# A change to a kernel

A Trainium2 kernel in raw Bass. Each change is traced through the code before it is run; then its result is given, and at the end why.

## The inputs

From the reference program:

~~~python
D_MODEL = 1024
BATCH = 1
SEQ = 512
DEPTH = 2
HEAD_DIM = 64
D_MIX = D_MODEL
D_FF = 2816
PLE_DIM = 256
ROPE_THETA = 10000.0
LN_EPS = 1e-5
RMS_EPS = 1e-6
NEG_INF = -1e30
LOG_FLOOR = 1e-30
ATTN_QBLK = 128
NSA_WIDTH = D_MIX // 4
NSA_HEADS = NSA_WIDTH // HEAD_DIM
NSA_KV = 1
CMP_LEN = 32
CMP_STRIDE = 16
CMP_HID = 256
SEL_BLOCK = 64
SEL_TOPN = 16
SEL_FORCE = 1e4
NSA_WINDOW = 512
NSA_QBLK = SEL_BLOCK
SWA_WIDTH = D_MIX // 4
SWA_HEADS = SWA_WIDTH // HEAD_DIM
SWA_KV = 2
SWA_WINDOW = 128
HGRN_WIDTH = D_MIX // 2
HGRN_HEADS = 4
HGRN_DIM = HGRN_WIDTH // HGRN_HEADS
HGRN_CHUNK = 64
N_IN = (NSA_WIDTH + 6 * NSA_KV * HEAD_DIM + 3 * NSA_HEADS
        + SWA_WIDTH + 2 * SWA_KV * HEAD_DIM + 4 * HGRN_WIDTH)
kernel_name = 'hybrid_nsa_swa_hgrn2_macaron_deepnorm'
_drawn_inputs = setup_inputs
def setup_inputs(seed: int = 0) -> dict:
    key = jax.random.key(seed)
    ks = jax.random.split(key, 20)
    f32 = jnp.float32
    beta = (8.0 * DEPTH) ** -0.25
    def nrm(k, shape, scale):
        return jax.random.normal(k, shape, f32) * scale
    return {
        'x': nrm(ks[0], (BATCH, SEQ, D_MODEL), 1.0),
        'p': nrm(ks[1], (DEPTH, BATCH, SEQ, PLE_DIM), 1.0),
        'ln_g': 1.0 + nrm(ks[2], (DEPTH, 3, D_MODEL), 0.02),
        'ln_b': nrm(ks[3], (DEPTH, 3, D_MODEL), 0.02),
        'ffn_w_gu': nrm(ks[4], (DEPTH, 2, D_MODEL, 2 * D_FF), D_MODEL ** -0.5),
        'ffn_w_down': nrm(ks[5], (DEPTH, 2, D_FF, D_MODEL), beta * D_FF ** -0.5),
        'w_in': nrm(ks[6], (DEPTH, D_MODEL, N_IN), D_MODEL ** -0.5),
        'w_out': nrm(ks[7], (DEPTH, D_MIX, D_MODEL), beta * D_MIX ** -0.5),
        'cmp_pos': nrm(ks[8], (DEPTH, CMP_LEN, HEAD_DIM), 0.1),
        'cmp_k_w1': nrm(ks[9], (DEPTH, CMP_LEN * HEAD_DIM, CMP_HID), (CMP_LEN * HEAD_DIM) ** -0.5),
        'cmp_k_w2': nrm(ks[10], (DEPTH, CMP_HID, HEAD_DIM), CMP_HID ** -0.5),
        'cmp_v_w1': nrm(ks[11], (DEPTH, CMP_LEN * HEAD_DIM, CMP_HID), (CMP_LEN * HEAD_DIM) ** -0.5),
        'cmp_v_w2': nrm(ks[12], (DEPTH, CMP_HID, HEAD_DIM), CMP_HID ** -0.5),
        'swa_sinks': nrm(ks[13], (DEPTH, SWA_HEADS), 0.5),
        'hgrn_lb_raw': nrm(ks[14], (DEPTH, HGRN_WIDTH), 0.1),
        'hgrn_norm_g': 1.0 + nrm(ks[15], (DEPTH, HGRN_WIDTH), 0.02),
        'ple_w': nrm(ks[16], (DEPTH, PLE_DIM, D_MODEL), beta * PLE_DIM ** -0.5),
        'ple_gate_w': nrm(ks[17], (DEPTH, D_MODEL, D_MODEL), D_MODEL ** -0.5),
        'ple_gate_b': nrm(ks[18], (DEPTH, D_MODEL), 0.02),
    }
def setup_inputs(seed=0):
    import zlib
    import numpy as np
    out = dict(_drawn_inputs(seed))
    spreads = {}
    factors = {'cmp_pos': 7.947,
     'cmp_k_w1': 4.628,
     'cmp_k_w2': 4.836,
     'swa_sinks': 8.0,
     'hgrn_lb_raw': 4.548,
     'hgrn_norm_g': 8.0,
     'ple_gate_b': 8.0}
    for name, (base, spread) in spreads.items():
        noise = np.random.default_rng([zlib.crc32(name.encode()), seed]).standard_normal(out[name].shape)
        drawn = base * np.exp(spread * noise) if base else spread * noise
        out[name] = __import__('jax').numpy.asarray(drawn.astype(out[name].dtype))
    for name, factor in factors.items():
        out[name] = (out[name] * factor).astype(out[name].dtype)
    return out
~~~

## The kernel

This version passes the check below. Parts that the changes do not touch are left out, as marked.

~~~python
from contextlib import ExitStack
import numpy as np
import concourse.bass as bass
from concourse import mybir
F32 = mybir.dt.float32
F32R = mybir.dt.float32r
ALU = mybir.AluOpType
ACT = mybir.ActivationFunctionType
AX = mybir.AxisListType
P = 128
D_MODEL, SEQ, DEPTH, D_FF, PLE_DIM = 1024, 512, 2, 2816, 256
HEAD_DIM, NSA_HEADS, SWA_HEADS, HGRN_HEADS = 64, 4, 4, 4
CMP_LEN, CMP_STRIDE, CMP_HID = 32, 16, 256
N_CMP = (SEQ - CMP_LEN) // CMP_STRIDE + 1
DT = D_MODEL // P
FT = D_FF // P
QT = SEQ // P
PT_ = PLE_DIM // P
KT = DT
# ... lines 20 to 25 left out
RAW, SPLIT = 3, 4
SBUF_BEGIN, SBUF_END = 16512, 229344
LEVELS, FINE = 7, 4
T_Q, T_CMP, T_KK, T_VV, T_GATE, T_SQ, T_SK, T_SV, T_HQ, T_HF, T_HI, T_HG = 0, 2, 3, 4, 5, 6, 8, 9, 10, 14, 18, 22
# ... lines 30 to 61 left out
def build(nc, x, p, ln_g, ln_b, ffn_w_gu, ffn_w_down, w_in, w_out, cmp_pos, cmp_k_w1, cmp_k_w2, cmp_v_w1,
          cmp_v_w2, swa_sinks, hgrn_lb_raw, hgrn_norm_g, ple_w, ple_gate_w, ple_gate_b, consts_d, rope_d, out):
    with ExitStack() as whole:
# ... lines 65 to 70 left out
        ps = whole.enter_context(nc.psum_tensor("banks", [P, 8, 512], F32))
        low = [SBUF_BEGIN]
        ident = place(low, "ident", [P, P])
        mean_w = place(low, "mean_w", [P, P])
        mask_r = place(low, "mask_r", [P, C_HG - C_MASK], F32R)
        ident_r = place(low, "ident_r", [P, P], F32R)
        hgp = place(low, "hgp", [P, DEPTH, 3, HGRN_HEADS])
        gbh = place(low, "gbh", [P, DEPTH * DT])
        sinks = place(low, "sinks", [P, DEPTH * SWA_HEADS])
        high = [SBUF_END - 4 * (3 * DT * SEQ + 2 * SEQ + P)]
        low[0] += (high[0] - low[0]) % (4 * P)
        raw = place(low, "w_raw", [P, RAW, KT, P])
        whi = place(low, "w_hi", [P, SPLIT, KT, P], F32R)
        wlo = place(low, "w_lo", [P, SPLIT, KT, P], F32R)
        STAGE_END = high[0]
        xhi = place(high, "xhi", [P, DT, SEQ], F32R)
        xT = place(high, "xT", [P, DT, SEQ])
        par = place(high, "par", [P, P])
        xsum = place(high, "xsum", [P, SEQ])
        shift = place(high, "shift", [P, SEQ])
        xlo = place(high, "xlo", [P, DT, SEQ], F32R)
        PG, PB, PGB, PNG, PLB = 0, 24 * DEPTH, 48 * DEPTH, 56 * DEPTH, 60 * DEPTH
        SIZE = {"y_raw": (2, 4, 2), "y_ok": (DT - 1, DT, DT - 1), "m0_mm": 1, "squared": (DT - 1, DT, DT - 1), "sq_used": DT - 1, "acc": DT - 2,
                "mean_mm": (2, 1, 2), "sq_mm": (2, 1, 2), "d2_out": (2, 1, 2), "v_out": (2, 1, 2), "r_out": (2, 1, 2),
                "scaled": (0, DT, 0), "affine": (0, DT, 0), "x_hi": (DT, 0, DT, 0), "x_lo": (DT, 0, DT, 0),
# ... lines 96 to 102 stand in the diff
                "ms_out": 4, "rs_act": 4, "o_done": 4, "pos_turned": 1, "pos_out": 1, "blk_zero": 1, "blk_done": 2,
                "rope_swap": 24, "rope_step": 6, "rope_out": 6, "swapped": 4,
                "sv_turned": 1, "sv_out": 1, "gate_turned": 1, "gates_in": 1, "hg_gated": 4, "hg_hi": 4, "hg_lo": 4,
                "cmp_mm": 8, "hid_act": 1, "hid_dve": 1, "hid_turned": 1, "hid_out": 1, "vc_zero": 1, "kc_mm": 1, "kc_out": 6,
                "sc_ready": 1, "sc_sub": 1, "sc_exp": 1, "pc_done": 1, "pct_ready": 1, "pct_out": 1,
                "half_done": DT, "s_ready": 24, "nb_ready": 24, "exp_done": 24, "p_norm": 24, "pt_ready": 24,
# ... lines 109 to 115 stand in the diff
            size = SIZE[name]
            if isinstance(size, int):
                return sems[name], size * i + n
            return sems[name], (i // len(size)) * sum(size) + sum(size[:i % len(size)]) + n
        steps = {"dve": 0, "act": 0}
        def then(eng, which, ins):
            ins.then_inc(sems[f"{which}_step"], 1)
            steps[which] += 1
            eng.wait_ge(sems[f"{which}_step"], steps[which])
        def piece_of(w, layer, k0, kt, c0, n=P):
            return w[layer].rearrange("(t p) n -> p t n", p=P)[:, k0:k0 + kt, c0:c0 + n]
        stream, split_at, first_of, cmp_at = [], [], {}, {}
        def add(src, kt, n=P, split=True, cmp=None):
# ... lines 129 to 133 left out
        for layer in range(DEPTH):
            for half in range(2):
                first_of["ffn", layer, half] = len(split_at)
# ... lines 137 to 170 left out
        def load_piece(sp, c):
            src, kt, n, _n, of_cmp = stream[c]
            if c >= RAW:
                _s, _k, _w, before, cmp = stream[c - RAW]
                if cmp is None:
                    sp.wait_ge(sems["lo_done"], before + 1)
# ... lines 177 to 188 left out
        def load_until(sp, state, c):
            while state[0] < min(c, len(stream)):
                load_piece(sp, state[0])
                state[0] += 1
        def split_hi(act, n):
            if n >= TOTAL:
                return
            c = split_at[n]
            act.wait_ge(raw_in[c % RAW], arrived(c))
            if n >= SPLIT:
                act.wait_ge(sems["mm_done"], n - SPLIT + 1)
            act.activation(part_view(whi, n), raw_view(c).rearrange("p k n -> p (k n)"), ACT.Copy).then_inc(sems["hi_done"], 1)
        def split_lo(dve, n):
            if n >= TOTAL:
                return
            dve.wait_ge(sems["hi_done"], n + 1)
            dve.tensor_tensor(part_view(wlo, n), raw_view(split_at[n]).rearrange("p k n -> p (k n)"), part_view(whi, n),
                              ALU.subtract).then_inc(sems["lo_done"], 1)
        def ahead(s):
            return (4, 5) if s == 3 else (6, 7) if s == 4 else (s + 3,)
        def three(pe, bank, w_hi, w_lo, x_hi, x_lo, first, last):
            pe.matmul(bank, w_hi, x_hi, start=first, stop=False)
            pe.matmul(bank, w_hi, x_lo, start=False, stop=False)
            return pe.matmul(bank, w_lo, x_hi, start=False, stop=last)
        def multiply(pe, n, bank, hi, lo, first=True, last=True, ks=None, ready=None, finish=True):
            kt = stream[split_at[n]][1]
            ks = range(kt) if ks is None else ks
            pe.wait_ge(sems["lo_done"], n + 1)
            slot = n % SPLIT
# ... lines 218 to 222 left out
            if finish:
                mm.then_inc(sems["mm_done"], 1)
        def multiply_first(pe, n, banks, version):
            for u in range(3):
                pe.wait_ge(sems["lo_done"], n + u + 1)
            for k in range(DT + 1):
                if k < DT:
                    pe.wait_ge(*upto("x_hi", version, k + 1))
                    for u in range(3):
                        slot = (n + u) % SPLIT
                        pe.matmul(ps[:, banks[u], :], whi[:, slot, k, :], xhi[:, k, :], start=(k == 0), stop=False)
                        pe.matmul(ps[:, banks[u], :], wlo[:, slot, k, :], xhi[:, k, :], start=False, stop=False)
                if k:
                    pe.wait_ge(*upto("x_lo", version, k))
                    for u in range(3):
                        slot = (n + u) % SPLIT
                        mm = pe.matmul(ps[:, banks[u], :], whi[:, slot, k - 1, :], xlo[:, k - 1, :], start=False, stop=(k == DT))
                        if k == DT:
                            mm.then_inc(sems["mm_done"], 1)
        HALVES = (slice(0, SEQ // 2), slice(SEQ // 2, SEQ))
        def multiply_halves(pe, n, banks, f, behind):
            for h, cols in enumerate(HALVES):
                x_hi, x_lo = ("x_hi_a", "x_hi_b")[h], ("x_lo_a", "x_lo_b")[h]
                for k in range(DT + 1):
                    if k < DT:
                        pe.wait_ge(*upto(x_hi, f, k + 1))
                        for u in range(3):
                            if h == 0 and k == 0:
                                pe.wait_ge(sems["lo_done"], n + u + 1)
                            slot, to = (n + u) % SPLIT, ps[:, banks[u], cols]
                            pe.matmul(to, whi[:, slot, k, :], xhi[:, k, cols], start=(k == 0), stop=False)
                            pe.matmul(to, wlo[:, slot, k, :], xhi[:, k, cols], start=False, stop=False)
                    if k:
                        pe.wait_ge(*upto(x_lo, f, k))
                        for u in range(3):
                            slot = (n + u) % SPLIT
                            mm = pe.matmul(ps[:, banks[u], cols], whi[:, slot, k - 1, :], xlo[:, k - 1, cols], start=False, stop=(k == DT))
                            if h == 1 and k == DT:
                                mm.then_inc(sems["mm_done"], 1)
# ... lines 262 to 279 left out
        def norm_act(act, i, version, between):
# ... lines 281 to 285 left out
            act.activation(shift[:], shift[:], ACT.Exp, scale=-0.5).then_inc(sems["r_out"], 1)
            for j in range(DT):
# ... lines 288 to 290 left out
                act.activation(xhi[:, j, :], xT[:, j, :], ACT.Identity, bias=b, scale=g).then_inc(sems["x_hi"], 1)
                act.activation(xT[:, j, :], xT[:, j, :], ACT.Identity, bias=b, scale=g).then_inc(sems["affine"], 1)
                if j == 4:
                    between()
        def x_low(dve, i, version, j):
            dve.wait_ge(*upto("affine", i, j + 1))
            dve.wait_ge(*upto("x_hi", version, j + 1))
            dve.tensor_tensor(xlo[:, j, :], xT[:, j, :], xhi[:, j, :], ALU.subtract).then_inc(sems["x_lo"], 1)
        def norm_dve(dve, i, version, eps, between=None):
# ... lines 300 to 309 left out
            dve.scalar_tensor_tensor(out=t, in0=ps[:, 7, :], scalar=eps, in1=r, op0=ALU.add, op1=ALU.subtract).then_inc(sems["v_out"], 1)
# ... lines 311 to 315 left out
            for j in range(DT):
                if j > 1:
                    dve.wait_ge(sems["dve_step"], centred[j])
                dve.tensor_tensor(xT[:, j, :], xT[:, j, :], t, ALU.mult).then_inc(sems["scaled"], 1)
# ... lines 320 to 326 left out
        def stats_act(act, i, h):
            cols, bank = HALVES[h], (6, 7)[h]
            act.wait_ge(*upto("mean_mm", i, h + 1))
            act.activation(shift[:, cols], ps[:, bank, cols], ACT.Square).then_inc(sems["d2_out"], 1)
        def root_act(act, i, h):
            cols = HALVES[h]
            act.wait_ge(*upto("v_out", i, h + 1))
            then(act, "act", act.activation(shift[:, cols], xsum[:, cols], ACT.Ln))
            act.activation(shift[:, cols], shift[:, cols], ACT.Exp, scale=-0.5).then_inc(sems["r_out"], 1)
        def tile_act(act, f, i, h, j):
            layer, which, cols = i // 3, i % 3, HALVES[h]
            scaled, x_hi, affine = (("scaled_a", "x_hi_a", "affine_a"), ("scaled_b", "x_hi_b", "affine_b"))[h]
# ... lines 339 to 341 left out
            act.activation(xhi[:, j, cols], xT[:, j, cols], ACT.Identity, bias=b, scale=g).then_inc(sems[x_hi], 1)
            act.activation(xT[:, j, cols], xT[:, j, cols], ACT.Identity, bias=b, scale=g).then_inc(sems[affine], 1)
        def variance_dve(dve, i, h, bank):
            cols = HALVES[h]
# ... lines 346 to 348 left out
            dve.scalar_tensor_tensor(out=xsum[:, cols], in0=ps[:, bank, cols], scalar=4.0 * LN_EPS, in1=shift[:, cols],
                                     op0=ALU.add, op1=ALU.subtract).then_inc(sems["v_out"], 1)
# ... lines 351 to 356 left out
        def centre_dve(dve, h, j):
            cols = HALVES[h]
            dve.tensor_tensor(xT[:, j, cols], xT[:, j, cols], ps[:, (6, 7)[h], cols], ALU.subtract).then_inc(sems["dve_step"], 1)
            steps["dve"] += 1
            return steps["dve"]
        def scale_dve(dve, h, j, centred):
            cols = HALVES[h]
            dve.wait_ge(sems["dve_step"], centred)
            dve.tensor_tensor(xT[:, j, cols], xT[:, j, cols], xsum[:, cols], ALU.mult).then_inc(sems[("scaled_a", "scaled_b")[h]], 1)
        def low_dve(dve, f, h, j):
            cols = HALVES[h]
            affine, x_hi, x_lo = (("affine_a", "x_hi_a", "x_lo_a"), ("affine_b", "x_hi_b", "x_lo_b"))[h]
            dve.wait_ge(*upto(affine, f, j + 1))
            dve.wait_ge(*upto(x_hi, f, j + 1))
            dve.tensor_tensor(xlo[:, j, cols], xT[:, j, cols], xhi[:, j, cols], ALU.subtract).then_inc(sems[x_lo], 1)
        at_f = [low[0]]
        hhi = place(at_f, "hhi", [P, FT, SEQ], F32R)
        hlo = place(at_f, "hlo", [P, FT, SEQ], F32R)
        gate = place(at_f, "gate", [P, 2, SEQ])
        prod = place(at_f, "prod", [P, 2, SEQ])
        sqsum = place(at_f, "sqsum", [P, SEQ])
        phi = place(at_f, "phi", [P, PT_, SEQ], F32R)
        plo = place(at_f, "plo", [P, PT_, SEQ], F32R)
        assert at_f[0] <= STAGE_END
        sq_f = [prod[:, 0, :], prod[:, 1, :]]
        pin = gate[:, :, :].rearrange("p a (b n) -> p (a b) n", n=PLE_DIM)
        UP = 2 * FT
        def ffn_of(layer, half):
# ... lines 385 to 391 stand in the diff
                slot = (last + part) % SPLIT
                for k in ks:
                    mm = three(pe, ps[:, bank, cols], whi[:, slot, k, :], wlo[:, slot, k, :], hhi[:, k0 + k, cols], hlo[:, k0 + k, cols],
                               k0 + k == 0, k0 + k == FT - 1)
                return mm
            for s in range(3, UP):
                q, u = s // 2, s % 2
                if q >= 2:
                    pe.wait_ge(*upto("h_done", f, q - 1))
                multiply(pe, n0 + s, 2 * (q % 2) + u, lambda k: xhi[:, k, :], lambda k: xlo[:, k, :])
            for j in range(DT - 1):
                for part, (k0, kt) in enumerate(DOWN):
# ... lines 404 to 413 left out
                    if (j, part) == (3, 0) and half:
                        pe.wait_ge(*upto("p_in", layer, 16 * QT))
                        for k in range(PT_):
                            for t in range(QT):
                                mm = pe.transpose(ps[:, 2 + k, t * P:(t + 1) * P], pin[:, t, k * P:(k + 1) * P], ident[:])
                            mm.then_inc(sems["p_turned"], 1)
            (a_, b_), sq, sq_b = HALVES, sq_f[(DT - 1) % 2], 2 if half else 3
            pe.wait_ge(*upto("y_ok", i, DT - 2))
            for part in range(3):
                pe.wait_ge(sems["lo_done"], last + part + 1)
# ... lines 424 to 434 left out
            pe.matmul(ps[:, 6, a_], mean_w[:], xT[:, DT - 1, a_], start=False, stop=True).then_inc(sems["mean_mm"], 1)
            pe.wait_ge(*upto("sq_half", f, 1))
            pe.matmul(ps[:, 7, a_], mean_w[:], sq[:, a_], start=False, stop=True).then_inc(sems["sq_mm"], 1)
            last_tile(0, 4, b_, range(3, DT)).then_inc(sems["mm_done"], 1)
            last_tile(1, 4, b_, range(DT)).then_inc(sems["mm_done"], 1)
            pe.wait_ge(*upto("v_out", i, 1))
            pe.matmul(ps[:, 7, b_], mean_w[:], xsum[:, b_], start=True, stop=False)
            last_tile(2, 4, b_, range(DOWN[2][1])).then_inc(sems["mm_done"], 1)
# ... lines 443 to 446 left out
        def second_mean(pe, f, i):
            pe.wait_ge(*upto("y_half", f, 2))
            pe.matmul(ps[:, 7, HALVES[1]], mean_w[:], xT[:, DT - 1, HALVES[1]], start=False, stop=True).then_inc(sems["mean_mm"], 1)
        def second_squares(pe, f, i, bank):
            pe.wait_ge(*upto("sq_half", f, 2))
            pe.matmul(ps[:, bank, HALVES[1]], mean_w[:], sq_f[(DT - 1) % 2][:, HALVES[1]], start=False, stop=True).then_inc(sems["sq_mm"], 1)
        def ffn_act(act, layer, half):
            f, i, version, n0 = ffn_of(layer, half)
            def silu(q):
                act.wait_ge(sems["mm_done"], n0 + 2 * q + 1)
                if q >= 2:
                    act.wait_ge(*upto("h_done", f, q - 1))
                act.activation(gate[:, q % 2, :], ps[:, 2 * (q % 2), :], ACT.Silu).then_inc(sems["gate_done"], 1)
            def hidden_hi(q):
                act.wait_ge(*upto("h_done", f, q + 1))
                act.activation(hhi[:, q, :], prod[:, q % 2, :], ACT.Copy).then_inc(sems["h_hi"], 1)
            for s in range(3, UP + 3 * DT):
# ... lines 464 to 473 left out
                if s >= UP:
# ... lines 475 to 483 left out
                    if half and (j, part) == (4, 0):
                        for k in range(PT_):
                            act.wait_ge(*upto("p_turned", layer, k + 1))
                            act.activation(phi[:, k, :], ps[:, 2 + k, :], ACT.Copy).then_inc(sems["p_hi"], 1)
            following = n0 + UP + 3 * DT
            def square(h):
# ... lines 490 to 492 left out
                act.activation(sq_f[(DT - 1) % 2][:, HALVES[h]], xT[:, DT - 1, HALVES[h]], ACT.Square).then_inc(sems["sq_half"], 1)
# ... lines 494 to 514 left out
        def ffn_dve(dve, layer, half):
            f, i, version, n0 = ffn_of(layer, half)
            def product(q):
                dve.wait_ge(*upto("gate_done", f, q + 1))
                dve.wait_ge(sems["mm_done"], n0 + 2 * q + 2)
# ... lines 520 to 526 left out
                dve.wait_ge(sems["mm_done"], n0 + UP + 3 * j + 3)
# ... lines 528 to 558 left out
                        dve.tensor_tensor(plo[:, k, :], ps[:, 2 + k, :], phi[:, k, :], ALU.subtract).then_inc(sems["p_lo"], 1)
            following, j = n0 + UP + 3 * DT, DT - 1
            def evict_half(h):
                if h == 0:
                    dve.wait_ge(*upto("half_mm", f, 1))
                else:
                    dve.wait_ge(sems["mm_done"], following)
                cols = HALVES[h]
                dve.tensor_tensor(xT[:, j, cols], xT[:, j, cols], ps[:, (5, 4)[h], cols], ALU.add).then_inc(sems["y_half"], 1)
# ... lines 568 to 613 left out
        def ffn_pool(pool, layer, half):
            i = ffn_of(layer, half)[1]
            for j in range(1, DT - 1):
# ... lines 617 to 619 left out
                pool.tensor_tensor(xsum[:], xT[:, 0, :] if j == 1 else xsum[:], xT[:, j, :], ALU.add).then_inc(sems["acc"], 1)
# ... lines 621 to 624 left out
        def ffn_sp(sp, state, layer, half):
            n0 = ffn_of(layer, half)[3]
            if half:
                load_until(sp, state, split_at[n0 + UP + 7])
                sp.wait_ge(*upto("h_done", 2 * layer + 1, FT))
                for t in range(QT):
                    sp.dma_start(pin[:, t, :], p[layer, 0, t * P:(t + 1) * P, :]).then_inc(sems["p_in"], 16)
            load_until(sp, state, split_at[n0 + UP + 3 * DT - 1] + 1)
        E_BANK, G_BANK, TURN_BANK = (0, 1, 2, 6, 7, 0, 3, 4), (3, 4, 5, 3, 4, 5, 6, 7), (0, 1, 2, 5)
        def embed_pe(pe, layer, at_, tiles):
            n, whole_ = first_of["ple", layer] + at_, PLE_ORDER[at_]
            pe.wait_ge(sems["lo_done"], n + 1)
            if at_ == 0:
                pe.wait_ge(*upto("p_lo", layer, PT_))
            hi, lo = (part_view(t, n).rearrange("p (k n) -> p k n", k=PT_) for t in (whi, wlo))
            for j in tiles:
                if j == 5:
                    pe.wait_ge(*upto("e_done", layer, 1))
                if j >= 6:
                    pe.wait_ge(*upto("e_act", layer, j - 2))
# ... lines 645 to 648 left out
            if tiles[-1] == whole_[-1]:
                mm.then_inc(sems["mm_done"], 1)
        def turn_out(pe, layer, tiles):
            for j in tiles:
                pe.wait_ge(*upto("e_done", layer, max(j + 1, 6)))
                if j >= 4:
                    pe.wait_ge(*upto("emptied", 1, j - 3))
                for t in range(QT):
                    mm = pe.transpose(ps[:, TURN_BANK[j % 4], t * P:(t + 1) * P], xT[:, j, t * P:(t + 1) * P], ident[:])
                mm.then_inc(sems["turned"], 1)
        def ple_pe(pe, layer):
            n0 = first_of["ple", layer]
            def gates_of(at_, j, need):
                pe.wait_ge(*upto("e_act" if j < 6 else "e_done", layer, need))
                multiply(pe, n0 + at_, G_BANK[j], lambda k: xhi[:, k, :], lambda k: xlo[:, k, :])
            def behind(h, k):
                if (h, k) == (0, 1):
                    embed_pe(pe, layer, 0, (1,))
                if (h, k) == (0, DT):
                    pe.wait_ge(*upto("v_out", 3 * layer + 2, 2))
                    embed_pe(pe, layer, 0, (2,))
            multiply_halves(pe, n0 + 1, (3, 4, 5), 2 * layer + 1, behind)
            embed_pe(pe, layer, 4, (3, 4, 5))
            gates_of(5, 3, 1)
            gates_of(6, 4, 2)
# ... lines 674 to 684 stand in the diff
            def sigm(j):
                act.wait_ge(sems["mm_done"], n0 + piece[j] + 1)
                if j >= 2:
                    act.wait_ge(*upto("e_done", layer, j - 1))
                act.activation(gate[:, j % 2, :], ps[:, G_BANK[j], :], ACT.Tanh, scale=0.5,
                               bias=gbh[:, DT * layer + j:DT * layer + j + 1]).then_inc(sems["e_act"], 1)
            def x_high(j):
                act.wait_ge(sems["mm_done"], n0 + 11)
                act.wait_ge(*upto("e_done", layer, max(j + 1, 6)))
                act.activation(xhi[:, j, :], xT[:, j, :], ACT.Copy).then_inc(sems["x_hi"], 1)
            for j in range(3):
                sigm(j)
                split_hi(act, n0 + 5 + j)
            split_hi(act, n0 + 8)
            for j in range(3, 6):
                sigm(j)
                split_hi(act, n0 + 6 + j)
            split_hi(act, n0 + 12)
            sigm(6)
            split_hi(act, n0 + 13)
            if layer < DEPTH - 1:
                for j in range(3):
                    x_high(j)
                sigm(7)
                for j in range(3, DT):
# ... lines 710 to 720 stand in the diff
                dve.wait_ge(*upto("e_act", layer, j + 1))
                then(dve, "dve", dve.scalar_tensor_tensor(out=prod[:, j % 2, :], in0=gate[:, j % 2, :], scalar=1.0,
                                                          in1=ps[:, E_BANK[j], :], op0=ALU.add, op1=ALU.mult))
                dve.scalar_tensor_tensor(out=xT[:, j, :], in0=prod[:, j % 2, :], scalar=0.5, in1=xT[:, j, :],
                                         op0=ALU.mult, op1=ALU.add).then_inc(sems["e_done"], 1)
            def x_lower(j):
                dve.wait_ge(*upto("x_hi", 4 * layer + 4, j + 1))
                dve.tensor_tensor(xlo[:, j, :], xT[:, j, :], xhi[:, j, :], ALU.subtract).then_inc(sems["x_lo"], 1)
            for j in range(3):
                combine(j)
                split_lo(dve, n0 + 5 + j)
            split_lo(dve, n0 + 8)
            for j in range(3, 6):
                combine(j)
                split_lo(dve, n0 + 6 + j)
            split_lo(dve, n0 + 12)
            combine(6)
            split_lo(dve, n0 + 13)
            if layer < DEPTH - 1:
                for j in range(3):
                    x_lower(j)
                combine(7)
                for j in range(3, DT):
# ... lines 744 to 750 stand in the diff
        proj = place(at_m, "proj", [P, 22, SEQ])
        lev = place(at_m, "lev", [P, 2 * LEVELS, SEQ])
        hmask = place(at_m, "hmask", [P, (FINE + 2) * P])
        reset = place(at_m, "reset", [P, SEQ])
        lsp = place(at_m, "lsp", [P, SEQ])
        lsg = place(at_m, "lsg", [P, SEQ])
        karg = place(at_m, "karg", [P, SEQ])
        logf = place(at_m, "logf", [P, SEQ])
        cum = place(at_m, "cum", [P, SEQ])
        qkd = place(at_m, "qkd", [P, 4, SEQ])
# ... lines 761 to 763 left out
        state = place(at_m, "state", [P, 2, P])
# ... lines 765 to 794 left out
        T_SK_SWAP, T_KK_SWAP = T_HQ + 2, T_HF + 2
# ... lines 796 to 798 left out
        def projected(eng, layer, tile):
            eng.wait_ge(*chunk_out(layer, ORDER.index(tile)))
# ... lines 801 to 825 left out
        def tokens(c):
            return slice(c * P, (c + 1) * P)
# ... lines 828 to 841 left out
        def in_pe(pe, layer):
            i, version, n0 = mix_of(layer)
# ... lines 844 to 945 left out
        def in_act(act, layer):
            i, version, n0 = mix_of(layer)
            def out(s):
                act.wait_ge(sems["mm_done"], n0 + s + 1)
# ... lines 950 to 1047 left out
        def in_dve(dve, layer):
            i, version, n0 = mix_of(layer)
            def out(s):
                dve.wait_ge(sems["mm_done"], n0 + s + 1)
# ... lines 1052 to 1214 left out
        def mix_sp(sp, state, layer):
            i, version, n0 = mix_of(layer)
# ... lines 1217 to 1231 left out
        SWA, SLC, WIN = range(3)
# ... lines 1233 to 1261 left out
        def scores(pe, layer, n):
# ... lines 1263 to 1272 left out
            for hh in range(2):
                qs = proj[half(hh), T_SQ + g if kind == SWA else (T_HQ + 1, T_HF + 1)[g], tokens(i)]
                if kind == SWA:
                    ks = T_SK if g == hh else T_SK_SWAP
                else:
                    ks = T_KK if kind - SLC == hh else T_KK_SWAP
# ... lines 1279 to 1304 left out
        def heads_pe(pe, layer):
            i_norm, version, n0 = mix_of(layer)
# ... lines 1307 to 1428 left out
        def heads_act(act, layer):
            i_norm, version, n0 = mix_of(layer)
# ... lines 1431 to 1434 left out
            def between(n):
                for g in HG_HI.get(n, ()):
                    act.wait_ge(sems["mm_done"], w0)
# ... lines 1438 to 1444 left out
                if n == HID_TURN:
                    act.wait_ge(*upto("hid_turned", layer, 1))
                    turned = ps[:, 7, 0:P].rearrange("p (m b n) -> p m b n", m=2, b=2)
                    act.activation(hid[:], turned[:, :, 0, :], ACT.Copy)
                    act.activation(hid_v, turned[:, :, 1:2, :].broadcast_to([P, 2, 4, 32]), ACT.Copy).then_inc(sems["hid_out"], 1)
                if n == KC_TURN:
# ... lines 1451 to 1455 left out
                    for q4 in range(4):
                        rows_ = slice(32 * q4, 32 * q4 + 32)
# ... lines 1458 to 1466 left out
            for n in range(UNITS + 4):
# ... lines 1468 to 1478 left out
                if n < UNITS:
# ... lines 1480 to 1483 left out
                    for hh in range(2):
                        e = act.activation(prob[n % 3][:, hh, 0:w_], ps[:, score_bank(n) + hh, 0:w_], ACT.Exp, scale=SCALE,
                                           bias=nb[:, n % 2, hh:hh + 1], accum_out=sums[:, n % 2, hh:hh + 1])
# ... lines 1487 to 1499 left out
        def heads_dve(dve, layer):
            i_norm, version, n0 = mix_of(layer)
            w0 = n0 + N_IN
            def between(n):
# ... lines 1504 to 1507 left out
                if n == HID_DVE:
                    dve.wait_ge(*upto("hid_act", layer, 1))
                    dve.scalar_tensor_tensor(out=hid_t, in0=hid_t, scalar=1.0, in1=ps[0:64, 5, 0:CMP_HID],
                                             op0=ALU.add, op1=ALU.mult).then_inc(sems["hid_dve"], 1)
                if n == SC_TURN:
# ... lines 1513 to 1515 left out
                    dve.tensor_tensor(p_cmp, sc, st_cmp[:, 0, :, None].broadcast_to([P, UN, NC]), ALU.subtract).then_inc(sems["sc_sub"], 1)
                if n == SC_TURN + 1:
# ... lines 1518 to 1524 left out
                    dve.tensor_tensor(p_cmp, p_cmp, st_cmp[:, 2, :, None].broadcast_to([P, UN, NC]), ALU.mult).then_inc(sems["pc_done"], 1)
            def half_out(c):
                dve.wait_ge(sems["mm_done"], w0 + c + 1)
                dve.scalar_tensor_tensor(out=xT[:, c, :], in0=xT[:, c, :], scalar=ALPHA, in1=ps[:, 7, :],
                                         op0=ALU.mult, op1=ALU.add).then_inc(sems["half_done"], 1)
# ... lines 1530 to 1543 left out
            def out_lo(g):
                dve.wait_ge(*upto("o_hi", layer, g + 1))
                j = GROUP_TILE[g]
                dve.tensor_tensor(xlo[:, j, :], ps[:, 6, :], xhi[:, j, :], ALU.subtract).then_inc(sems["o_lo"], 1)
            for n in range(UNITS + 4):
                if 0 < n < UNITS:
                    row_max(dve, layer, n)
                for g in HG_LO.get(n, ()):
                    dve.wait_ge(*upto("hg_hi", layer, g + 1))
                    dve.tensor_tensor(xlo[:, 4 + g, :], proj[:, T_HI + g, :], xhi[:, 4 + g, :], ALU.subtract).then_inc(sems["hg_lo"], 1)
# ... lines 1554 to 1562 left out
            def add(a, bank, sem):
                dve.wait_ge(sems["mm_done"], w0 + DT + a + 1)
                dve.tensor_tensor(xT[:, a, :], xT[:, a, :], ps[:, bank, :], ALU.add).then_inc(sems[sem], 1)
            def less(a, sem):
                return dve.tensor_tensor(xT[:, a, :], xT[:, a, :], shift[:], ALU.subtract).then_inc(sems[sem], 1)
# ... lines 1568 to 1571 left out
            for a in range(4):
                add(a, ATT_BANK[a], "y_raw")
                split_lo(dve, w0 + DT + 4 + a)
# ... lines 1575 to 1580 left out
            for a in range(4, DT):
                dve.wait_ge(sems["dve_step"], ready)
                add(a, ATT_BANK[a], "y_ok")
                if a < DT - 1:
                    ready = pre(a + 1)
                    split_lo(dve, w0 + 2 * DT + a - 4)
            norm_dve(dve, i_norm, version + 1, LN_EPS, lambda: split_lo(dve, w0 + 2 * DT + 3))
        def heads_pool(pool, layer):
            i = mix_of(layer)[0]
            for j in range(1, DT - 1):
                pool.wait_ge(*upto("y_ok", i, j + 1))
                if j > 1:
                    pool.wait_ge(*upto("acc", i, j - 1))
                pool.tensor_tensor(xsum[:], xT[:, 0, :] if j == 1 else xsum[:], xT[:, j, :], ALU.add).then_inc(sems["acc"], 1)
        at_s = [low[0]]
        xin = place(at_s, "xin", [P, QT, D_MODEL])
        rows = place(at_s, "rows", [P, P])
# ... lines 1598 to 1610 stand in the diff
                               (hgrn_norm_g.rearrange("l (j q) -> (l j) q", q=P), PNG, 4 * DEPTH),
                               (hgrn_lb_raw.rearrange("l (j q) -> (l j) q", q=P), PLB, 4 * DEPTH)):
                sp.dma_start(rows[r0:r0 + n, :], src).then_inc(sems["rows_in"], 16)
# ... lines 1614 to 1641 stand in the diff
            act.wait_ge(sems["lbt"], 4)
            act.activation(lbs[:, 5, :], lbs[:, 5, :], ACT.Ln).then_inc(sems["lba"], 1)
            act.wait_ge(sems["masks_in"], 16)
            act.activation(mask_r[:], masks[:], ACT.Copy)
# ... lines 1646 to 1660 stand in the diff
            r0, r1 = par[:, PLB:PLB + 4], par[:, PLB + 4:PLB + 8]
            dve.tensor_scalar(gbh[:], par[:, PGB:PGB + DT * DEPTH], 0.5, None, ALU.mult)
            dve.tensor_tensor(lbs[:, 0, :], r0, r1, ALU.max).then_inc(sems["lbt"], 1)
            dve.wait_ge(sems["lbt"], 2)
            dve.tensor_tensor(lbs[:, 1, :], r0, lbs[:, 0, :], ALU.subtract)
            dve.tensor_tensor(lbs[:, 2, :], r1, lbs[:, 0, :], ALU.subtract).then_inc(sems["lbt"], 1)
            dve.wait_ge(sems["lba"], 1)
            dve.tensor_tensor(lbs[:, 5, :], lbs[:, 3, :], lbs[:, 4, :], ALU.add).then_inc(sems["lbt"], 1)
            dve.wait_ge(sems["lba"], 2)
            dve.tensor_tensor(hgp[:, 1, 1, :], lbs[:, 1, :], lbs[:, 5, :], ALU.subtract).then_inc(sems["lbt"], 1)
            dve.tensor_tensor(hgp[:, 1, 0, :], lbs[:, 2, :], lbs[:, 5, :], ALU.subtract).then_inc(sems["lbt"], 1)
            dve.wait_ge(sems["lbt"], 6)
            dve.tensor_scalar(hgp[:, 1, 0, :], hgp[:, 1, 0, :], LN_FLOOR, None, ALU.max)
            dve.memset(hgp[:, 0, 0, :], LN_FLOOR).then_inc(sems["lbt"], 1)
            dve.wait_ge(sems["fixed"], 1)
            dve.wait_ge(sems["lbt"], 7)
# ... lines 1677 to 1691 stand in the diff
                state = [0]
                start_sp(sp, state)
                for layer in range(DEPTH):
                    ffn_sp(sp, state, layer, 0)
                    mix_sp(sp, state, layer)
                    ffn_sp(sp, state, layer, 1)
                    ple_sp(sp, state, layer)
                end_sp(sp)
            @block.gpsimd
            def _(pool):
                start_pool(pool)
                for layer in range(DEPTH):
# ... lines 1704 to 1708 left out
            def _(pe):
                start_pe(pe)
                for layer in range(DEPTH):
# ... lines 1712 to 1717 left out
            def _(act):
# ... lines 1719 to 1726 left out
            def _(dve):
# ... lines 1728 to 1750 left out
~~~

## The check

Each version is built for the chip and then run in the instruction-level simulator with its race detector on. The run must end, and the outputs must be finite and agree with the reference within bounds. A version can fail by a data race, a semaphore race, a deadlock, NaN or inf, wrong values, a read of memory that it has not written, or a refusal by the build. The simulator fills memory that was never written with NaN and refuses most reads of bytes that still belong to an earlier tile.

## Change 1, to the kernel above

~~~diff
--- before.py
+++ after.py
@@ -96,7 +96,7 @@
                 "half_mm": 1, "y_half": 2, "sq_half": 2, "scaled_a": DT, "affine_a": DT, "x_hi_a": DT, "x_lo_a": DT,
                 "scaled_b": DT, "affine_b": DT, "x_hi_b": DT, "x_lo_b": DT,
                 "gate_done": FT, "h_done": FT, "h_hi": FT, "h_lo": FT,
-                "p_in": 16 * QT, "p_turned": PT_, "p_hi": PT_, "p_lo": PT_, "e_act": DT, "e_done": DT,
+                "p_in": 16 * QT, "p_turned": PT_, "p_hi": PT_, "p_lo": PT_, "e_act": (DT, DT + 1), "e_done": (DT, DT + 1),
                 "misc_in": 16 * 3, "aux_in": 16 * 3, "rope_in": 16 * 2, "made": 4, "out_act": 15, "out_dve": 11,
                 "a0": 4, "d0": 4, "a1": 4, "d1": 4, "d2": 4, "p2": 4, "lev_exp": 8, "a2": 4, "d3": 4, "c_mm": 16, "att_done": 16,
                 "b4_mm": 17, "b4_out": 17, "st_mm": 12, "st_out": 12, "pv_done": 16, "o_raw": 4, "sq_done": 4, "ms_mm": 4,
@@ -109,7 +109,7 @@
                 "ev_act": 24, "v_done": 24, "o_hi": 4, "o_lo": 4, "turned": DT, "emptied": DT}
         sems = {name: nc.alloc_semaphore(name) for name in SIZE}
         for name in ("hi_done", "lo_done", "mm_done", "dve_step", "act_step", "ident_in", "x_in0", "x_in1", "rows_in", "masks_in", "sinks_in",
-                     "par_in", "lbt", "lba", "fixed", "stored"):
+                     "mean_in", "gate_half", "last_turned", "last_out", "par_in", "lbt", "lba", "fixed", "stored"):
             sems[name] = nc.alloc_semaphore(name)
         raw_in = [nc.alloc_semaphore(f"raw_in{k}") for k in range(RAW)]
         def upto(name, i, n):
@@ -385,7 +385,8 @@
             return 2 * layer + half, 3 * layer + 2 * half, 4 * layer + 2 * half, first_of["ffn", layer, half]
         def ffn_pe(pe, layer, half):
             f, i, version, n0 = ffn_of(layer, half)
-            multiply_first(pe, n0, (0, 1, 2), version)
+            if f:
+                multiply_first(pe, n0, (0, 1, 2), version)
             last = n0 + UP + 3 * (DT - 1)
             def last_tile(part, bank, cols, ks):
                 k0 = DOWN[part][0]
@@ -674,11 +675,33 @@
             gates_of(7, 5, 3)
             embed_pe(pe, layer, 8, (6, 7))
             gates_of(9, 6, 4)
-            if layer == DEPTH - 1:
+            if layer < DEPTH - 1:
+                gates_of(10, 7, 5)
+            else:
                 turn_out(pe, layer, (0, 1, 2, 3))
-            gates_of(10, 7, 5)
-            if layer == DEPTH - 1:
-                turn_out(pe, layer, (4, 5, 6, 7))
+                last_gate(pe, layer)
+                turn_out(pe, layer, (4, 5, 6))
+                turn_last(pe, layer, 1)
+        LAST_BANK, LAST_TURN = (7, 6), (5, 7)
+        def last_gate(pe, layer):
+            n = first_of["ple", layer] + 10
+            slot = n % SPLIT
+            pe.wait_ge(sems["lo_done"], n + 1)
+            for h, cols in enumerate(HALVES):
+                pe.wait_ge(*(upto("e_act", layer, 7) if h else upto("e_done", layer, 5)))
+                for k in range(DT):
+                    mm = three(pe, ps[:, LAST_BANK[h], cols], whi[:, slot, k, :], wlo[:, slot, k, :], xhi[:, k, cols], xlo[:, k, cols],
+                               k == 0, k == DT - 1)
+                    if (h, k) == (1, 4):
+                        turn_last(pe, layer, 0)
+                mm.then_inc(sems["mm_done" if h else "gate_half"], 1)
+        def turn_last(pe, layer, h):
+            pe.wait_ge(*upto("e_done", layer, DT + h))
+            if h == 0:
+                pe.wait_ge(*upto("emptied", 1, 4))
+            for t in (2 * h, 2 * h + 1):
+                mm = pe.transpose(ps[:, LAST_TURN[h], tokens(t)], xT[:, DT - 1, tokens(t)], ident[:])
+            mm.then_inc(sems["last_turned"], 1)
         def ple_act(act, layer):
             n0 = first_of["ple", layer]
             piece = (1, 2, 3, 5, 6, 7, 9, 10)
@@ -710,11 +733,20 @@
                     x_high(j)
                 split_hi(act, n0 + 14)
             else:
-                for j in range(3):
+                for j in range(4):
                     out_tile(act, j)
-                sigm(7)
-                for j in range(3, DT):
+                for h, cols in enumerate(HALVES):
+                    if h:
+                        act.wait_ge(sems["mm_done"], n0 + 11)
+                    else:
+                        act.wait_ge(sems["gate_half"], 1)
+                        act.wait_ge(*upto("e_done", layer, 6))
+                    act.activation(gate[:, 1, cols], ps[:, LAST_BANK[h], cols], ACT.Tanh, scale=0.5,
+                                   bias=gbh[:, DT * layer + 7:DT * layer + 8]).then_inc(sems["e_act"], 1)
+                for j in range(4, DT - 1):
                     out_tile(act, j)
+                act.wait_ge(sems["last_out"], 2)
+                act.dma_start(last_rows(1), xo[:, 2:4, tokens(DT - 1)]).then_inc(sems["stored"], 16)
         def ple_dve(dve, layer):
             n0 = first_of["ple", layer]
             def combine(j):
@@ -744,7 +776,15 @@
                     x_lower(j)
                 split_lo(dve, n0 + 14)
             else:
-                combine(7)
+                for h, cols in enumerate(HALVES):
+                    dve.wait_ge(*upto("e_act", layer, DT + h))
+                    then(dve, "dve", dve.scalar_tensor_tensor(out=prod[:, 1, cols], in0=gate[:, 1, cols], scalar=1.0,
+                                                              in1=ps[:, E_BANK[7], cols], op0=ALU.add, op1=ALU.mult))
+                    dve.scalar_tensor_tensor(out=xT[:, 7, cols], in0=prod[:, 1, cols], scalar=0.5, in1=xT[:, 7, cols],
+                                             op0=ALU.mult, op1=ALU.add).then_inc(sems["e_done"], 1)
+                    dve.wait_ge(sems["last_turned"], h + 1)
+                    dve.tensor_copy(xo[:, 2 * h:2 * h + 2, tokens(DT - 1)],
+                                    ps[:, LAST_TURN[h], cols].rearrange("p (t n) -> p t n", n=P)).then_inc(sems["last_out"], 1)
         def ple_sp(sp, state, layer):
             load_until(sp, state, split_at[first_of["ple", layer] + 10] + 1)
         at_m = [low[0]]
@@ -1598,13 +1638,14 @@
         lbs = place(at_s, "lbs", [P, 6, HGRN_HEADS])
         masks = place(at_s, "masks", [P, C_HG - C_MASK])
         xo = xin
+        def load_x(eng, f, ts):
+            for t in ts:
+                eng.dma_start(xin[:, t, f * SEQ:(f + 1) * SEQ], x[0, t * P:(t + 1) * P, f * SEQ:(f + 1) * SEQ]).then_inc(sems[f"x_in{f}"], 16)
         def start_sp(sp, state):
             sp.dma_start(ident[:], consts_d[:, C_ID:C_ID + P]).then_inc(sems["ident_in"], 16)
-            for f in range(2):
-                for t in range(QT):
-                    sp.dma_start(xin[:, t, f * SEQ:(f + 1) * SEQ], x[0, t * P:(t + 1) * P, f * SEQ:(f + 1) * SEQ]).then_inc(sems[f"x_in{f}"], 16)
-                load_until(sp, state, f + 1)
+            load_x(sp, 0, (0, 1))
             load_until(sp, state, 3)
+            load_x(sp, 1, range(QT))
             for src, r0, n in ((ln_g.rearrange("l t (j q) -> (l t j) q", q=P), PG, 24 * DEPTH),
                                (ln_b.rearrange("l t (j q) -> (l t j) q", q=P), PB, 24 * DEPTH),
                                (ple_gate_b.rearrange("l (j q) -> (l j) q", q=P), PGB, 8 * DEPTH),
@@ -1614,28 +1655,69 @@
             sp.dma_start(masks[:], consts_d[:, C_MASK:C_HG]).then_inc(sems["masks_in"], 16)
             sp.dma_start(sinks[:], swa_sinks.rearrange("l h -> (l h)").partition_broadcast(P)).then_inc(sems["sinks_in"], 16)
         def start_pool(pool):
-            pool.memset(mean_w[:], 1.0 / D_MODEL)
+            pool.memset(mean_w[:], 1.0 / D_MODEL).then_inc(sems["mean_in"], 1)
             pool.memset(hgp[:, 0, 1, :], 0.0).then_inc(sems["fixed"], 1)
-        def start_pe(pe):
-            pe.wait_ge(sems["ident_in"], 16)
-            for j in range(DT):
-                if j % 4 == 0:
-                    pe.wait_ge(sems[f"x_in{j // 4}"], 16 * QT)
+        X_BANK = (3, 4, 5, 6, 7, 3, 4, 5)
+        def warm(pe, n):
+            for _ in range(n):
+                pe.matmul(ps[:, 7, 0:P], mean_w[:], mean_w[:], start=True, stop=True)
+        def turn_in(pe, tiles):
+            for j in tiles:
                 if j >= 5:
                     pe.wait_ge(*upto("emptied", 0, j - 4))
                 for t in range(QT):
-                    mm = pe.transpose(ps[:, 3 + j % 5, tokens(t)], xin[:, t, tokens(j)], ident[:])
+                    mm = pe.transpose(ps[:, X_BANK[j], tokens(t)], xin[:, t, tokens(j)], ident[:])
                 mm.then_inc(sems["turned"], 1)
+        def first_products(pe, u, ks):
+            pe.wait_ge(sems["lo_done"], u + 1)
+            for k in ks:
+                pe.wait_ge(*upto("x_hi", 0, k + 1))
+                pe.wait_ge(*upto("x_lo", 0, k + 1))
+                mm = three(pe, ps[:, u, :], whi[:, u, k, :], wlo[:, u, k, :], xhi[:, k, :], xlo[:, k, :], k == 0, k == DT - 1)
+            if k == DT - 1:
+                mm.then_inc(sems["mm_done"], 1)
+        def start_pe(pe):
+            pe.wait_ge(sems["mean_in"], 1)
+            warm(pe, 14)
+            pe.wait_ge(sems["ident_in"], 16)
+            pe.wait_ge(sems["x_in0"], 16 * QT)
+            turn_in(pe, range(4))
+            warm(pe, 4)
+            first_products(pe, 0, range(4))
+            first_products(pe, 1, range(4))
+            pe.wait_ge(sems["x_in1"], 16 * QT)
+            turn_in(pe, range(4, DT))
+            first_products(pe, 2, range(4))
             pe.wait_ge(*upto("emptied", 0, 4))
             pe.wait_ge(sems["rows_in"], 16 * 5)
             pe.transpose(ps[:, 6, 0:P], rows[:], ident[:]).then_inc(sems["par_in"], 1)
+            for u in range(3):
+                first_products(pe, u, range(4, DT))
         def start_act(act):
+            load_x(act, 0, (2, 3))
             act.preload_act_table_set("natural_log_exp_and_others")
-            for j in range(DT):
-                act.wait_ge(*upto("emptied", 0, j + 1))
-                act.activation(xhi[:, j, :], xT[:, j, :], ACT.Copy).then_inc(sems["x_hi"], 1)
-                if j in (1, 2, 3, 5):
-                    split_hi(act, (1, 2, 3, 5).index(j))
+            def high(j):
+                act.wait_ge(*upto("turned", 0, j + 1))
+                act.activation(xhi[:, j, :], ps[:, X_BANK[j], :], ACT.Copy).then_inc(sems["x_hi"], 1)
+            def whole_tile(j):
+                act.wait_ge(*upto("x_lo", 0, j + 1))
+                act.activation(xT[:, j, :], ps[:, X_BANK[j], :], ACT.Copy).then_inc(sems["emptied"], 1)
+            high(0)
+            split_hi(act, 0)
+            high(1)
+            high(2)
+            high(3)
+            split_hi(act, 1)
+            whole_tile(0)
+            whole_tile(1)
+            split_hi(act, 2)
+            whole_tile(2)
+            whole_tile(3)
+            for j in range(4, DT):
+                high(j)
+            split_hi(act, 3)
+            for j in range(4, DT):
+                whole_tile(j)
             act.wait_ge(sems["lbt"], 3)
             act.activation(lbs[:, 3, :], lbs[:, 1, :], ACT.Exp)
             act.activation(lbs[:, 4, :], lbs[:, 2, :], ACT.Exp).then_inc(sems["lba"], 1)
@@ -1646,15 +1728,19 @@
             act.activation(ident_r[:], ident[:], ACT.Copy)
             act.preload_act_table_set("silu_and_others")
         def start_dve(dve):
-            for j in range(DT + 1):
-                if j < DT:
-                    dve.wait_ge(*upto("turned", 0, j + 1))
-                    dve.tensor_copy(xT[:, j, :], ps[:, 3 + j % 5, :]).then_inc(sems["emptied"], 1)
-                if j:
-                    dve.wait_ge(*upto("x_hi", 0, j))
-                    dve.tensor_tensor(xlo[:, j - 1, :], xT[:, j - 1, :], xhi[:, j - 1, :], ALU.subtract).then_inc(sems["x_lo"], 1)
-                if j in (2, 3, 4, 6):
-                    split_lo(dve, (2, 3, 4, 6).index(j))
+            def low_part(j):
+                dve.wait_ge(*upto("x_hi", 0, j + 1))
+                dve.tensor_tensor(xlo[:, j, :], ps[:, X_BANK[j], :], xhi[:, j, :], ALU.subtract).then_inc(sems["x_lo"], 1)
+            low_part(0)
+            split_lo(dve, 0)
+            low_part(1)
+            low_part(2)
+            low_part(3)
+            split_lo(dve, 1)
+            split_lo(dve, 2)
+            for j in range(4, DT):
+                low_part(j)
+            split_lo(dve, 3)
             dve.wait_ge(sems["par_in"], 1)
             dve.tensor_copy(par[:], ps[:, 6, 0:P]).then_inc(sems["lbt"], 1)
             dve.wait_ge(sems["lbt"], 1)
@@ -1677,15 +1763,23 @@
             for l in range(DEPTH):
                 d = dve.tensor_tensor(hgp[:, l, 2, :], hgp[:, l, 1, :], hgp[:, l, 0, :], ALU.subtract)
             d.then_inc(sems["lbt"], 1)
+            dve.wait_ge(*upto("emptied", 0, DT))
+        def last_rows(h):
+            return out[0, 2 * h * P:2 * (h + 1) * P, (DT - 1) * P:DT * P].rearrange("(t p) n -> p t n", p=P)
         def out_tile(act, j):
             act.wait_ge(*upto("turned", 1, j + 1))
             act.activation(xo[:, :, tokens(j)], ps[:, TURN_BANK[j % 4], :].rearrange("p (t n) -> p t n", n=P), ACT.Copy).then_inc(sems["emptied"], 1)
         def end_sp(sp):
-            for f in range(2):
-                sp.wait_ge(*upto("emptied", 1, 4 * f + 4))
-                for t in range(QT):
-                    sp.dma_start(out[0, t * P:(t + 1) * P, f * SEQ:(f + 1) * SEQ], xo[:, t, f * SEQ:(f + 1) * SEQ]).then_inc(sems["stored"], 16)
-            sp.wait_ge(sems["stored"], 16 * 2 * QT)
+            sp.wait_ge(*upto("emptied", 1, 4))
+            for t in range(QT):
+                sp.dma_start(out[0, t * P:(t + 1) * P, 0:SEQ], xo[:, t, 0:SEQ]).then_inc(sems["stored"], 16)
+            sp.wait_ge(sems["last_out"], 1)
+            sp.dma_start(last_rows(0), xo[:, 0:2, tokens(DT - 1)]).then_inc(sems["stored"], 16)
+            sp.wait_ge(*upto("emptied", 1, DT - 1))
+            for h in range(2):
+                rows_ = out[0, 2 * h * P:2 * (h + 1) * P, SEQ:(DT - 1) * P].rearrange("(t p) n -> p t n", p=P)
+                sp.dma_start(rows_, xo[:, 2 * h:2 * h + 2, SEQ:(DT - 1) * P]).then_inc(sems["stored"], 16)
+            sp.wait_ge(sems["stored"], 16 * (QT + 4))
         with nc.Block() as block:
             @block.sync
             def _(sp):
~~~

### Trace

1. Hunks in order.
- `SIZE`: `e_act` and `e_done` become `(DT, DT + 1)`.
- Semaphores `mean_in`, `gate_half`, `last_turned` and `last_out` are added.
- `ffn_pe`: `multiply_first` is skipped for f = 0.
- `ple_pe`: the last layer's tile 7 is split into column halves, gates in banks 7 and 6, turns in banks 5 and 7.
- `ple_act` and `ple_dve`: tanh, combine and copy-out of tile 7 by halves; ACT issues one store.
- `start_sp` and `start_act`: the x loads are split over two queues and reordered.
- `start_pool` and `start_pe`: `mean_in`, warm matmuls in bank 7, `X_BANK`, and `first_products` into banks 0 to 2.
- `start_act` and `start_dve`: xhi and xlo now come from PSUM, and xT is written by ACT in `whole_tile`, which increments `emptied`.
- `start_dve` ends with a wait for `emptied` 8. `end_sp` stores in new pieces.

2. Counts of `e_act` and `e_done`. By `upto`, layer 0 has base 0 and layer 1 has base 8. Layer 1 makes 7 + 2 = 9 increments of each: `sigm` and `combine` for tiles 0 to 6, then two halves. `upto("e_act", layer, DT + h)` gives 16 and 17, which match.

3. Do the split x loads mix their increments? `x_in0` gets two DMAs from SP and two from ACT. The only wait is `16 * QT` = 64, the full sum, so no partial count is consumed. `x_in1` gets four from SP and is waited at 64. `stored` gets 4 + 1 + 2 from SP and 1 from ACT, 8 in all, and `QT + 4` = 8.

4. `mean_w` before `warm`. The memset increments `mean_in` and PE waits for 1. Warm matmuls write bank 7, columns 0 to 127. The next writer of that bank is PE itself with tile 4, and the skill's PSUM page has PSUM writes landing in issue order. No reader sees the warm result.

5. Can the start sequence deadlock? ACT: high 0, split 0, high 1 to 3, split 1, whole 0 and 1, split 2, whole 2 and 3, high 4 to 7, split 3, whole 4 to 7. DVE: low 0, lo 0, low 1 to 3, lo 1, lo 2, low 4 to 7, lo 3. PE: turns 0 to 3, products 0 and 1 (k 0 to 3), turns 4 to 7, product 2 (k 0 to 3), par, then k 4 to 7.
- Whole 0 needs x_lo 1, which DVE gives after high 0.
- Split 2 follows whole 1, which needs x_lo 2; DVE reaches that before lo 2.
- High 4 needs turn 4, after product 1, which needs lo_done 2 and x_lo 4. Both come earlier.
- Turn 7 needs emptied 3, from whole 2, ahead of high 4 on ACT.
- Piece 3 reuses raw slot 0 and needs lo_done 1.
No cycle appears.

6. Split groups in banks 0 to 2. `first_products(pe, 0, range(4))` starts at k = 0 and leaves the group open; `range(4, DT)` resumes without start. Nothing else touches banks 0 to 2 in between, so the bits survive. `mm_done` rises to 1, 2, 3 in order of u, as `multiply_first` did.

7. Reuse of input banks inside the start. Tile 5 writes bank 3 after emptied 1, tile 6 bank 4 after 2, tile 7 bank 5 after 3. The par transpose writes bank 6 after emptied 4. `high(j)` precedes `low_part(j)` through `x_hi`, and `whole_tile(j)` follows through `x_lo`, so ACT and DVE do not read one tile's bank together. `low_part` takes one PSUM input and one SBUF input, which is legal on VectorE.

8. Who orders the first FFN writes after the last reads of banks 3, 4, 5 and 7? Those banks now hold tiles 5, 6, 7 and 4, last read by `whole_tile(5)`, `(6)`, `(7)` and `(4)` on ACT. PE leaves `start_pe`, finds f = 0, skips `multiply_first`, and enters `for s in range(3, UP)`.
For s = 3: q = 1, u = 1, bank `2 * (q % 2) + u` = 3. The `q >= 2` wait does not fire. `multiply` waits `lo_done >= n + 1` = 4; lines 218 to 222 are left out, but no `ready` is passed.
So the last waits PE makes on ACT's and DVE's work before writing bank 3 are emptied 4, x_hi 8, x_lo 8 and lo_done 4.

9. Do any of these imply `whole_tile(5)` is complete? Its increment takes `emptied` from 5 to 6, and PE never waits above 4 here. x_hi 8 comes from `high(7)`, ahead of every late whole tile on ACT. x_lo 8 comes from DVE `low_part(7)`, which waits only for x_hi. lo_done 4 comes from `split_lo(3)`, which waits hi_done 4 from `split_hi(3)`, placed on ACT before `for j in range(4, DT): whole_tile(j)`. `dve.wait_ge(*upto("emptied", 0, DT))` stands later, after `split_lo(3)`, so its knowledge does not travel with lo_done 4.
Hence the read of `ps[:, 3, :]` by ACT in `whole_tile(5)` and the s = 3 matmul write of that bank by PE have no ordering path.

10. Was it ordered before? Formerly DVE emptied tile 5 first, ACT's x_hi 6 waited for `emptied`, and PE's wait for x_hi 8 carried that through. Reading x_hi from PSUM and moving the xT copy afterwards removed the path. In time, 36 matmuls for k 4 to 7 of three pieces lie between x_lo 8 and s = 3, so the values would likely be right; a lag is not an order, though.

11. The s = 4 write has q = 2 and waits h_done 1. DVE gives that after the end of `start_dve`, hence after emptied 8. Only bank 3 at s = 3 is open.

12. The tail, banks. Gate half 0 writes bank 7 after e_done 5, when `E_BANK[4]` = 7 is used up. Half 1 writes bank 6 after e_act 7, when `G_BANK[6]` = 6 is read. Turn 0 writes bank 5 after emptied 4 of the output, covering `TURN_BANK[3]`. Turn 1 writes bank 7 after e_done 9, beyond the tanh of half 0. Tile 7's embedding stays in bank 4, untouched by turns 4 to 6 in banks 0, 1, 2.

13. The tail, progress. `turn_last(0)` inside half 1 waits e_done 8, which needs e_act 8 and gate_half 1, incremented after half 0; ACT reaches it after out tiles 0 to 3. DVE waits last_turned 1, which PE gives at (1, 4). Half 1 then finishes, mm_done reaches n0 + 11, and the rest drains. `tanh` half 0 overwrites `gate[:, 1]` after e_done 6, when tile 5 is done with it.

14. The stores. SP stores tiles 0 to 3 after emptied 4, rows 0 to 255 of tile 7 after last_out 1, and tiles 4 to 6 after emptied 7. ACT stores the other half after last_out 2. Together they cover the output once.

15. Weighing. The tail, counts and start progress close. The single fault is step 9: on every schedule, ACT's read of bank 3 in `whole_tile(5)` and PE's s = 3 write lack an order. A detector following semaphore order should report it; one that looks only at overlap in time might not. The forecast is a data race on PSUM bank 3 at the first FFN's fourth piece.

Verdict before the run: it fails with a data race (chance of passing: 20 in 100).

### Result

The version failed with a data race.

~~~text
PsumBankConflict: PSUM bank conflict (core 0): PE WRITE(banks) and the earlier Activation READ(banks) both use PSUM bank 3, partitions 0-31, and nothing orders them: the earlier instruction is Activation instruction #20 and engine PE is only synchronized with Activation instructions through #18.
Prior Instruction I-13816 : ACT Activation wait:S[x_lo]>=6 out=[dt.float32@xT_60_set+2560:[[4096, 128], [1, 512]]] in=[dt.float32@banks_set+1536:[[4096, 128], [1, 512]], 0, 1, 0] func=ActivationFunctionType.Copy  update:S[emptied]++1
Current Instruction I-1422 :  PE Matmult wait:S[lo_done]>=4 out=[dt.float32@banks_set+1536:[[4096, 128], [1, 512]]] in=[dt.float32r@xhi_59_set:[[4096, 128], [1, 512]], dt.float32r@w_hi_57_set+3072:[[4096, 128], [1, 128]]] start_tensor_calc=True stop_tensor_calc=False tile_size=(128, 128) tile_position=(0, 0) 
~~~

## Trying a fix

Step 9 found this fault: in the message, the Activation read at banks offset 1536 with emptied++ is whole_tile(5) on bank 3, and the PE write waiting lo_done>=4 is s = 3. PE's synchronization ends at Activation #18, before #20. PE must wait for emptied 6.

~~~diff
--- before.py
+++ after.py
@@ -1694,4 +1694,5 @@
             for u in range(3):
                 first_products(pe, u, range(4, DT))
+            pe.wait_ge(*upto("emptied", 0, 6))
         def start_act(act):
             load_x(act, 0, (2, 3))
~~~

The sixth increment of emptied comes from whole_tile(5), so the s = 3 write is ordered after its read. The new wait cannot close a cycle: ACT reaches that tile after split_hi(3) and x_lo 6, neither of which needs a later PE product. No count changes, and h_done 1 orders the later FFN banks after emptied 8. The remaining risk is a second fault hidden by this one, most likely in the rebuilt tail or in left-out lines. Chance of passing: 84 in 100.

The patched version passed the check.

The run confirms that the wait for `emptied` 6 closes the reported conflict and that the start still ends; the feared second fault in the tail did not show. The patched version was not run on a chip. This cures the fault with the exact count needed. It gives up the overlap of `whole_tile(4)` and `whole_tile(5)` with the s = 3 products; ACT runs `whole_tile(4)` first, so `emptied` 6 covers both, though only `whole_tile(5)` reads bank 3. The wait could also stand in `ffn_pe` when f = 0.

## Why change 1 failed

The rule, from the Trainium skill's page "PSUM — Partial Sum Buffer", is that two engines' accesses to one bank and quadrant need an order.

Before the change DVE made the copy out of the bank, ACT's `x_hi` waited for `emptied`, and PE's wait for `x_hi` carried the order. On a chip an actual overlap raises `PSUM_COLLISION` and can corrupt the read; whether timing would overlap them is not run.

The trace in hindsight. The forecast was right, and by the real cause: steps 8 and 9 decide the case, and they hold.

Step 10 is false in "36 matmuls for k 4 to 7 of three pieces lie between x_lo 8 and s = 3". PE waits for `x_lo` 8 at k = 7 of piece 0, so only 3 + 12 + 12 = 27 are sure to follow it.

Step 8 rested partly on the left-out lines of `multiply`; the message settles that no further wait protects the write. Step 15's doubt about a detector that looks only at overlap in time is settled too: the message reports missing order. The patched version's pass shows no other fault that the check catches, including in the tail.

To carry over. When a change moves the last read of a PSUM bank behind the signals that its next writer waits for, trace from that last read's own increment to the first write of each reused bank, including writes whose guarding wait is skipped in the first trips.
